# A change to a kernel

A Trainium2 kernel in raw Bass. Each change is traced through the code before it is run; then its result is given, and at the end why.

## The inputs

From the reference program:

~~~python
D_MODEL = 2048
BATCH = 1
SEQ = 512
DEPTH = 1
HEAD_DIM = 64
MIX_WIDTH = D_MODEL
NSA_HEADS = MIX_WIDTH // 2 // HEAD_DIM
NSA_KV_HEADS = NSA_HEADS // 4
NSA_GROUP = NSA_HEADS // NSA_KV_HEADS
SWA_HEADS = (MIX_WIDTH - NSA_HEADS * HEAD_DIM) // HEAD_DIM
SWA_KV_HEADS = SWA_HEADS // 8
SWA_GROUP = SWA_HEADS // SWA_KV_HEADS
CMP_LEN = 32
CMP_STRIDE = 16
CMP_HIDDEN = 4 * HEAD_DIM
SEL_BLOCK = 64
N_SEL = 16
NSA_WINDOW = 512
SWA_WINDOW = 128
NUM_BUCKETS = 32
REL_MAX_DISTANCE = 1024
N_BIAS_HEADS = NSA_HEADS + SWA_HEADS
D_FF = -(-8 * D_MODEL // (3 * 256)) * 256
QBLOCK = 128
RMS_EPS = 1e-5
NEG_INF = -1e30
FORCE_SCORE = 1e6
SPLIT_SIZES = (
    NSA_HEADS * HEAD_DIM,
    NSA_KV_HEADS * HEAD_DIM, NSA_KV_HEADS * HEAD_DIM,
    NSA_KV_HEADS * HEAD_DIM, NSA_KV_HEADS * HEAD_DIM,
    NSA_KV_HEADS * HEAD_DIM, NSA_KV_HEADS * HEAD_DIM,
    NSA_HEADS * 3,
    SWA_HEADS * HEAD_DIM,
    SWA_KV_HEADS * HEAD_DIM, SWA_KV_HEADS * HEAD_DIM,
)
def setup_inputs(seed: int = 0) -> dict:
    key = jax.random.key(seed)
    ks = jax.random.split(key, 18)
    f32 = jnp.float32
    nrm = lambda k, shape, s: jax.random.normal(k, shape, f32) * s
    return {
        "x": nrm(ks[0], (BATCH, SEQ, D_MODEL), 1.0),
        "rel_bias": nrm(ks[1], (NUM_BUCKETS, N_BIAS_HEADS), 0.5),
        "norm_mix": 1.0 + nrm(ks[2], (DEPTH, D_MODEL), 0.02),
        "norm_ffn": 1.0 + nrm(ks[3], (DEPTH, D_MODEL), 0.02),
        "w_in": nrm(ks[4], (DEPTH, D_MODEL, PROJ_WIDTH), D_MODEL ** -0.5),
        "b_in": nrm(ks[5], (DEPTH, PROJ_WIDTH), 0.02),
        "cmp_pos_k": nrm(ks[6], (DEPTH, CMP_LEN, HEAD_DIM), 0.1),
        "cmp_pos_v": nrm(ks[7], (DEPTH, CMP_LEN, HEAD_DIM), 0.1),
        "cmp_k_w1": nrm(ks[8], (DEPTH, CMP_LEN * HEAD_DIM, CMP_HIDDEN), (CMP_LEN * HEAD_DIM) ** -0.5),
        "cmp_k_w2": nrm(ks[9], (DEPTH, CMP_HIDDEN, HEAD_DIM), CMP_HIDDEN ** -0.5),
        "cmp_v_w1": nrm(ks[10], (DEPTH, CMP_LEN * HEAD_DIM, CMP_HIDDEN), (CMP_LEN * HEAD_DIM) ** -0.5),
        "cmp_v_w2": nrm(ks[11], (DEPTH, CMP_HIDDEN, HEAD_DIM), CMP_HIDDEN ** -0.5),
        "sinks": nrm(ks[12], (DEPTH, SWA_HEADS), 1.0),
        "w_out": nrm(ks[13], (DEPTH, MIX_WIDTH, D_MODEL), MIX_WIDTH ** -0.5),
        "w_gate": nrm(ks[14], (DEPTH, D_MODEL, D_FF), D_MODEL ** -0.5),
        "w_up": nrm(ks[15], (DEPTH, D_MODEL, D_FF), D_MODEL ** -0.5),
        "w_down": nrm(ks[16], (DEPTH, D_FF, D_MODEL), D_FF ** -0.5),
        "norm_final": 1.0 + nrm(ks[17], (D_MODEL,), 0.02),
    }
def setup_inputs(seed=0):
    import zlib
    import numpy as np
    out = dict(_drawn_inputs(seed))
    spreads = {}
    factors = {'norm_mix': 8.0,
     'norm_ffn': 4.053,
     'b_in': 2.941,
     'cmp_pos_k': 8.0,
     'sinks': 28.849,
     'norm_final': 8.004,
     'cmp_pos_v': 8.0}
    for name, (base, spread) in spreads.items():
        noise = np.random.default_rng([zlib.crc32(name.encode()), seed]).standard_normal(out[name].shape)
        drawn = base * np.exp(spread * noise) if base else spread * noise
        out[name] = __import__('jax').numpy.asarray(drawn.astype(out[name].dtype))
    for name, factor in factors.items():
        out[name] = (out[name] * factor).astype(out[name].dtype)
    return out
~~~

## The kernel

This version passes the check below. Parts that the changes do not touch are left out, as marked.

~~~python
import math
from contextlib import ExitStack
import numpy as np
import concourse.bass as bass
from concourse import mybir
F32 = mybir.dt.float32
F32R = mybir.dt.float32r
ALU = mybir.AluOpType
ACT = mybir.ActivationFunctionType
AX = mybir.AxisListType
P = 128
SEQ = 512
D_MODEL = 2048
HEAD_DIM = 64
NSA_HEADS = 16
# ... lines 16 to 25 left out
RMS_EPS = 1e-5
# ... lines 27 to 29 left out
TT = SEQ // P
N_CMP = (SEQ - CMP_LEN) // CMP_STRIDE + 1
UNIT_KT = 4
UNIT_COLS = 512
UNIT = UNIT_KT * UNIT_COLS
# ... lines 35 to 52 left out
MINI_RAW, MINI_RING = 4, 2
# ... lines 54 to 76 left out
HALF_COLS = UNIT_COLS // 2
HALF_KT = KT // 2
# ... lines 79 to 127 left out
    before = sum(16 for past in OUT_SLOTS for at in past.values() if at == slot)
# ... lines 129 to 238 left out
def build(nc, x, x_turned, vec_columns, row_bias, rel_turned, w_in, cmp_k_w1, cmp_k_w2, cmp_v_w1, cmp_v_w2,
# ... lines 240 to 245 left out
    with ExitStack() as ctx:
# ... lines 247 to 253 left out
        stats = sb("stats", [P, 4, 3, TT])
        valid = sb("valid", [P, 1])
        squares_by_row = sb("squares_by_row", [P, TT, 4])
# ... lines 257 to 360 left out
        def s_split(name, low):
            if name == "S3":
                return (act_lo if low else act_hi)[:, 0:HALF_KT, HALF_TOK:SEQ]
# ... lines 364 to 402 left out
        quarters_r = late[:, 2 * UNIT:3 * UNIT].rearrange(
# ... lines 404 to 411 left out
        h_last = late[:, 4 * UNIT:5 * UNIT].rearrange("p (f t a c) -> p f t a c", f=2, t=2, a=2)
# ... lines 413 to 417 left out
        def sums(name, half):
            at = PIECE_AT if name == "T2" else 0
            return half_of(x_plain, name, half, at).rearrange("p (q i c) -> p q i c", q=2, i=2)
        sum_11, sum_7, sum_3 = sums("T2", 1), sums("T3", 0), sums("T3", 1)
# ... lines 422 to 427 stand in the diff
        b_tile = vecs[:, 0:PROJ_TILES]
        g_mix = vecs[:, 32:32 + KT]
        g_ffn = vecs[:, 32 + KT:32 + 2 * KT]
        pos = [vecs[:, 64 + CMP_LEN * s:64 + CMP_LEN * (s + 1)] for s in range(2)]
# ... lines 432 to 539 left out
        g_final_in = sem("g_final_in")
        parts_made = sem("parts_made")
        rows_done = sem("rows_done")
        y_made = sem("y_made")
        out_squared = sem("out_squared")
        out_mean = sem("out_mean")
        out_root = sem("out_root")
        out_rstd = sem("out_rstd")
        z_made = sem("z_made")
        out_scaled = [sem(f"out_scaled{s}") for s in range(2)]
        out_saved = sem("out_saved")
# ... lines 551 to 559 left out
        def stack_sources(r):
# ... lines 561 to 566 left out
            for n, t in enumerate([K_B] if group_b else [K_S + kv // 2, K_W + kv // 2]):
                src = tile_of(t)[f:f + 64, :]
                k_hi = w_lo[:, slot, 2 * SEQ * n:2 * SEQ * n + SEQ]
                k_lo = w_lo[:, slot, 2 * SEQ * n + SEQ:2 * SEQ * (n + 1)]
# ... lines 571 to 574 left out
            for o in range(4):
                f = 64 * (o % 2)
                src = tile_of(q0 + o // 2)[f:f + 64, :]
                stack = w_hi[:, slot, SEQ * o:SEQ * (o + 1)]
                his.append((src, stack[f:f + 64, :], -SCALE))
                los.append((len(his), src, stack[f:f + 64, :], stack[64 - f:128 - f, :], -SCALE))
            return his, los
        def stack_part(r, part):
            ends = [0] + [stack_keys(r) + 2 * n for n in range(STACK_PARTS)]
            return ends[part], ends[part + 1]
        def last_bank(i, dq):
            return banks[4 * (i % 2) + dq]
        def ring(step):
            return (step + 1) % RING
        def unit_at(step):
            if step < N_IN:
                return IN_UNITS[step][2], IN_UNITS[step][4]
            return len(OUT_KTS[step - OUT0]), UNIT_COLS
        def out_raw(n):
            if n in (0, 2):
                return mini_raw[:, :, :].rearrange("p s c -> p (s c)")
            return raw[:, (2, 3)[n // 2], 0:UNIT_COLS * len(OUT_KTS[n])]
        def raw_unit(slot, kt=UNIT_KT, cols=UNIT_COLS):
# ... lines 598 to 602 left out
        def _(sp):
# ... lines 604 to 610 left out
            def load_x(c):
# ... lines 612 to 614 left out
                sp.dma_start(x_chunk[c % X_CHUNKS],
                             x_turned[UNIT_COLS * c:UNIT_COLS * (c + 1), :].rearrange(
# ... lines 617 to 695 left out
            def load_table(h):
# ... lines 697 to 699 left out
                sp.dma_start((tables if h < NSA_HEADS else tables_b)[:, h % 4, :],
                             bass.AP(bias_dram, h * P * BIAS_W + P - 1 + first,
                                     [[BIAS_W - 1, P], [1, SEQ - first]])).then_inc(table_sem(h), 16)
# ... lines 703 to 726 left out
            def load_out_quad(g, role):
                slot, k0 = OUT_SLOTS[g][role], HALF_K * (role[1] == "2")
                c0 = HALF_K * (role[2] == "2") + HALF_COLS * g
                sp.dma_start(out_quad(g, role).rearrange("p (t c) -> p t c", t=HALF_KT),
                             rows(w_out, k0, HALF_KT, c0, HALF_COLS)).then_inc(quad_in[slot], 16)
# ... lines 732 to 753 left out
            def load_quad(n, role):
                slot = QUAD_SLOT[n][role]
                if n < DOWN0:
# ... lines 757 to 759 left out
                    sp.dma_start(slot_flat(slot).rearrange("p (t c) -> p t c", t=HALF_KT),
                                 rows(w, k0, HALF_KT, c0, HALF_COLS)).then_inc(quad_in[slot], 16)
# ... lines 762 to 854 left out
            def load_unit(dq):
                slot = QUAD_SLOT[GROUPS][dq]
                sp.dma_start(slot_flat(slot).rearrange("p (t c) -> p t c", t=UNIT_KT),
                             rows(w_down, UNIT_COLS * LAST_BLOCK, UNIT_KT, UNIT_COLS * dq, UNIT_COLS))\
# ... lines 859 to 890 left out
                if more:
                    for r in range(3, 7):
                        sp.wait_ge(piece_done, P0[n] + 2 * r + 2)
                        load_h(chunk + 1, r)
# ... lines 895 to 907 stand in the diff
            nc.gpsimd.memset(valid[:, :], 1.0).then_inc(consts_made, 1)
            pool.wait_ge(consts_made, 2)
            nc.gpsimd.affine_select(out=ident[:, :], in_=ident[:, :], compare_op=ALU.not_equal,
                                    fill=1.0, base=0, pattern=[[-1, P]], channel_multiplier=1)\
              .then_inc(consts_made, 1)
            pool.wait_ge(consts_made, 3)
# ... lines 914 to 926 stand in the diff
                kt, cols = unit_at(step)
                if step == OUT0:
                    for part in (1, 2):
                        act.wait_ge(mini_in[part], 16 * (N_MINI // MINI_RAW + 2))
# ... lines 931 to 935 left out
                nc.scalar.activation(w_hi[:, ring(step), 0:kt * cols], src, ACT.Copy)\
                  .then_inc(hi_done, 1)
            def first_split_hi(t):
                act.wait_ge(first_in[t] if t < UNIT_KT - 1 else raw_in[0], 16)
                cols = slice(UNIT_COLS * t, UNIT_COLS * (t + 1))
                nc.scalar.activation(w_hi[:, ring(0), cols], raw[:, 0, cols], ACT.Copy)\
                  .then_inc(first_hi if t < UNIT_KT - 1 else hi_done, 1)
            def load_first(t):
                _, k, _, c0, n = IN_UNITS[0]
                act.dma_start(raw[:, 0, UNIT_COLS * t:UNIT_COLS * (t + 1)],
                              w_in[P * (k + t):P * (k + t + 1), c0:c0 + n])\
                  .then_inc(first_in[t] if t < UNIT_KT - 1 else raw_in[0], 16)
            def half_hi(n):
                act.wait_ge(raw_in[1] if n else w_half_in, 16)
                cols = slice(UNIT // 2 * n, UNIT // 2 * (n + 1))
                nc.scalar.activation(w_hi[:, ring(1), cols], raw[:, 1, cols], ACT.Copy)\
                  .then_inc(hi_done if n else first_hi, 1)
            def input_tile(k):
# ... lines 954 to 959 left out
                nc.scalar.activation(act_hi[:, k, :], x_raw(k), ACT.Copy, scale=g_mix[:, k:k + 1])\
                  .then_inc(act_hi_done, 1)
            def square_tile(k):
                if k >= 4:
                    act.wait_ge(square_added, k - 3)
                nc.scalar.activation(in_square[k % 4], x_raw(k), ACT.Square).then_inc(squared, 1)
            def mini_hi_of(m):
# ... lines 967 to 969 left out
                nc.scalar.activation(mini_hi[:, m % MINI_RING, :], mini_raw[:, m % MINI_RAW, :],
                                     ACT.Copy).then_inc(mini_hi_done, 1)
            def early_hi():
                act.wait_ge(mini_in[0], 16 * (N_MINI // MINI_RAW + 2))
                act.wait_ge(mini_done, N_MINI)
                nc.scalar.activation(mini_hi[:, :, :], mini_raw[:, 0:2, :], ACT.Copy)\
                  .then_inc(mini_hi_done, 1)
            def mini_bias(run):
                for t in range(read_before(run + 1) - read_before(run)):
# ... lines 979 to 981 left out
                    nc.scalar.activation(p, p, ACT.Identity, bias=b_tile[:, tile:tile + 1])\
                      .then_inc(mini_biased, 1)
            def root(n):
                act.wait_ge(mean_ready, 2 * n)
                nc.scalar.activation(square[0], sumsq, ACT.Sqrt).then_inc(root_ready, 1)
                nc.scalar.activation(root_r, mean_r, ACT.Sqrt).then_inc(root_ready, 1)
            def add_bias(g):
                for t in range(TT):
# ... lines 990 to 992 left out
                    nc.scalar.activation(p, p, ACT.Identity, bias=b_tile[:, tile:tile + 1])\
                      .then_inc(biased, 1)
            def stack_hi_of(r, part):
# ... lines 996 to 1008 left out
                for src, dst, scale in stack_sources(r)[0][first:last]:
                    nc.scalar.activation(dst, src, ACT.Copy, scale=scale).then_inc(stack_hi, 1)
# ... lines 1011 to 1056 left out
            def exps(x):
# ... lines 1058 to 1064 left out
                for i in range(TT):
# ... lines 1066 to 1068 left out
                    nc.scalar.activation(p, p, ACT.Exp, scale=-1.0, bias=stats[:, n % 4, 0, i:i + 1],
                                         accum_out=stats[:, n % 4, 1, i:i + 1]).then_inc(exped, 1)
                if kind == "b":
                    nc.scalar.activation(stats[:, n % 4, 2, :], stats[:, n % 4, 0, :], ACT.Exp,
                                         bias=sink_sb[:, 0, h - NSA_HEADS:h - NSA_HEADS + 1])\
                      .then_inc(exped, 1)
            def copies(x):
                kind, _ = ITEMS[x]
                act.wait_ge(first_transposed, x + 1)
                if kind == "c":
                    if PREVIOUS_C[x] is not None:
                        act.wait_ge(pv_done, PV_BEFORE[PREVIOUS_C[x]] + 1)
                    nc.scalar.activation(pcT, banks[T_AT[0]][:, :], ACT.Copy).then_inc(copied, 1)
# ... lines 1082 to 1087 left out
                for b, dst, cols in T_COPIES["b" if kind == "b" else "n"][0:2]:
                    dst_t = pT_of(x)[n % 4]
                    nc.scalar.activation(dst_t[:, dst:dst + cols], banks[T_AT[b]][:, 0:cols],
                                         ACT.Copy).then_inc(copied, 1)
# ... lines 1092 to 1095 left out
            def waiting_hi(t):
                act.wait_ge(mini_done, N_MINI - MINIS_PER_RUN + t // MINI_KT + 1)
                act.wait_ge(o_hi, output_of(t) + 1)
                nc.scalar.activation(act_hi[:, t, :], proj_q[:, t, :], ACT.Copy).then_inc(oa_hi, 1)
# ... lines 1100 to 1126 left out
            def s_hi_of(n):
# ... lines 1128 to 1131 left out
                nc.scalar.activation(s_split(name, 0), s_sum(name), ACT.Copy).then_inc(s_hi, 1)
            def out_piece_hi(g, k):
# ... lines 1134 to 1143 left out
                nc.scalar.activation(piece_hi(p), out_quad(g, role)[:, PIECE * part:PIECE * (part + 1)],
                                     ACT.Copy).then_inc(piece_hi_done, 1)
# ... lines 1146 to 1153 left out
            def square_row(g, i):
# ... lines 1155 to 1160 left out
                nc.scalar.activation(row_junk, x2_row(i, g), ACT.Square,
                                     accum_out=squares_by_row[:, i, g:g + 1]).then_inc(row_squared, 1)
# ... lines 1163 to 1187 left out
            def piece_hi_of(n, k):
# ... lines 1189 to 1205 left out
                nc.scalar.activation(piece_hi(p), piece_raw(n, k), ACT.Copy).then_inc(piece_hi_done, 1)
            def row_root_of(half):
                act.wait_ge(row_mean, half + 1)
                nc.scalar.activation(stats[:, 1, 0, 2 * half:2 * half + 2],
                                     stats[:, 0, 0, 2 * half:2 * half + 2], ACT.Sqrt)\
                  .then_inc(row_root, 1)
            def scale_rows(half):
                act.wait_ge(row_rstd, half + 1)
                act.wait_ge(x2_saved, 32 * 3)
                for i in (2 * half, 2 * half + 1):
                    rstd_i = stats[:, 0, 1, i:i + 1]
                    nc.scalar.activation(x2[:, i, 1024:1792], x2[:, i, 1024:1792], ACT.Copy,
                                         scale=rstd_i).then_inc(row_scaled[1], 1)
                    nc.scalar.activation(x2[:, i, 1792:2048], x2_last[:, i, 1, :], ACT.Copy,
                                         scale=rstd_i).then_inc(row_scaled[1], 1)
# ... lines 1221 to 1223 left out
            def raise_b(name):
                n = ("B21", "B12", "B22").index(name)
                kh = int(name[1]) - 1
                for t in range(HALF_KT):
                    act.wait_ge(turned, 4 * (n + 1) + t // 2 + 1)
                    nc.scalar.activation(x_full(name)[:, HALF_TOK * t:HALF_TOK * (t + 1)],
                                         turned_tile(name, t), ACT.Copy,
                                         scale=g_ffn[:, HALF_KT * kh + t:HALF_KT * kh + t + 1])\
# ... lines 1232 to 1298 left out
            def h_hi_of(block, j):
                if block == LAST_BLOCK:
# ... lines 1301 to 1303 left out
                    src, dst = quarter(f, t), h_last[:, f, t, :, :].rearrange("p a c -> p (a c)")
# ... lines 1305 to 1320 left out
                nc.scalar.activation(dst, src, ACT.Copy).then_inc(h_hi_done, 1)
            def copy_p1(n):
# ... lines 1323 to 1325 left out
                nc.scalar.activation(u_sum[n % 2], banks[4 * (n % 2)][:, :], ACT.Copy)\
# ... lines 1327 to 1353 left out
            def unit_hi_of(dq):
                slot = QUAD_SLOT[GROUPS][dq]
                act.wait_ge(quad_in[slot], arrived(GROUPS, dq))
                if dq:
                    act.wait_ge(piece_done, P0[LAST_DOWN] + 4 * dq)
                nc.scalar.activation(last_hi[dq], slot_flat(slot), ACT.Copy).then_inc(unit_hi, 1)
            for n in range(DOWN0, GROUPS):
                for k in range(14):
                    piece_hi_of(n, k)
                    if n == DOWN0 and k in (0, 2, 5):
                        h_hi_of(LAST_BLOCK, (0, 2, 5).index(k) + 1)
                    if n == LAST_DOWN and k in (9, 11):
# ... lines 1366 to 1388 stand in the diff
            def then(ins):
                chain[0] += 1
                ins.then_inc(dve_chain, 1)
                dve.wait_ge(dve_chain, chain[0])
# ... lines 1393 to 1400 left out
            def add_square(k, n):
# ... lines 1402 to 1405 left out
                else:
                    dve.wait_ge(square_added, n)
                    nc.vector.tensor_tensor(sumsq, sumsq, sq, ALU.add).then_inc(square_added, 1)
            def first_split_lo(t):
# ... lines 1410 to 1415 left out
                cols = slice(UNIT_COLS * t, UNIT_COLS * (t + 1))
# ... lines 1417 to 1419 left out
            def half_lo(n):
# ... lines 1421 to 1424 left out
                cols = slice(UNIT // 2 * n, UNIT // 2 * (n + 1))
# ... lines 1426 to 1428 left out
            def input_tile(k):
                dve.wait_ge(act_hi_done, k + 1)
                nc.vector.scalar_tensor_tensor(act_lo[:, k, :], x_raw(k),
                                               g_mix[:, k:k + 1], act_hi[:, k, :].bitcast(F32),
                                               ALU.mult, ALU.subtract).then_inc(act_lo_done, 1)
            def newton(mean, root_of, y, t, made=None, count=1):
                then(nc.vector.reciprocal(y, root_of))
                then(nc.vector.tensor_tensor(t, y, y, ALU.mult))
                then(nc.vector.tensor_tensor(t, t, mean, ALU.mult))
                then(nc.vector.tensor_scalar(t, t, -0.5, 1.5, ALU.mult, ALU.add))
                if made is None:
                    then(nc.vector.tensor_tensor(y, y, t, ALU.mult))
                else:
                    nc.vector.tensor_tensor(y, y, t, ALU.mult).then_inc(made, 1)
                    dve.wait_ge(made, count)
            def mean_square(bank, n):
                dve.wait_ge(sum_ready, n)
                dve.wait_ge(square_added, KT * n)
                nc.vector.tensor_scalar(mean_r, SETS[1][1][:, 0:TT], 1.0 / D_MODEL, RMS_EPS, ALU.mult,
                                        ALU.add).then_inc(mean_ready, 1)
                dve.wait_ge(mean_ready, 1)
                nc.vector.tensor_scalar(sumsq, bank[:, :], 1.0 / D_MODEL, RMS_EPS, ALU.mult, ALU.add)\
                  .then_inc(mean_ready, 1)
            def rstd_of(n):
                dve.wait_ge(mean_ready, 2 * n)
                dve.wait_ge(root_ready, 2 * n)
                newton(sumsq, square[0], rstd, square[1])
# ... lines 1456 to 1466 left out
            def scale_rows(g):
                dve.wait_ge(row_bias_in, 32)
                tile, biases = (V_S, row_biases[0]) if g == 2 else (V_W, row_biases[1])
                for j in range(TT):
# ... lines 1471 to 1478 left out
                    nc.vector.scalar_tensor_tensor(
                        dst, bank[:, 2 * P:2 * P + n], r, biases[:, 2 * P:2 * P + n],
                        ALU.mult, ALU.add).then_inc(bank_read, 1)
# ... lines 1482 to 1491 left out
            def mini_out(run):
                dve.wait_ge(mini_done, run_end(run))
                for t in range(read_before(run + 1) - read_before(run)):
                    nc.vector.tensor_tensor(tile_of(MINI_RUNS[run][1] + t), banks[mini_bank(run, t)][:, :],
                                            rstd, ALU.mult).then_inc(mini_read, 1)
# ... lines 1497 to 1519 left out
            nc.vector.tensor_scalar(rel_t, rel_rows, -1.0, None, ALU.mult).then_inc(rel_read, 1)
# ... lines 1521 to 1661 left out
            def normalise(x):
                kind, h = ITEMS[x]
                if kind == "c":
# ... lines 1665 to 1672 left out
                    nc.vector.tensor_tensor(p, p, rec.unsqueeze(3).to_broadcast([P, TT, 2, 32]),
                                            ALU.mult).then_inc(normed, 1)
# ... lines 1675 to 1809 left out
            def add_rest(g, n):
# ... lines 1811 to 1817 left out
                nc.vector.tensor_tensor(r, r, out_u, ALU.add).then_inc(rest_added, 1)
# ... lines 1819 to 1896 left out
            def row_mean_of(half):
                mean = stats[:, 0, 0, 2 * half:2 * half + 2]
# ... lines 1899 to 1903 left out
            def scale_rows(half):
                mean, y, t = (stats[:, 0, m, 2 * half:2 * half + 2] for m in range(3))
# ... lines 1906 to 1948 left out
            def gate_or_up(n, f, t):
                block, up = divmod(n, 2)
                if up:
                    done = 3 * block + {(1, 1): 0, (0, 1): 1, (1, 0): 2}[f, t]
                    if done:
                        dve.wait_ge(h_made, done)
# ... lines 1955 to 1968 left out
            def c22(n):
                dve.wait_ge(piece_done, P0[n] + 10)
                dve.wait_ge(v_made, OUT_GROUPS - 1 + n)
                nc.vector.tensor_tensor(gate_or_up(n, 1, 1), v_sum, banks[4 * (n % 2) + 3][:, :],
                                        ALU.add).then_inc(c22_made, 1)
            def c12(n):
                dve.wait_ge(piece_done, P0[n] + 12)
                nc.vector.tensor_tensor(gate_or_up(n, 0, 1), v_sum, banks[4 * (n % 2) + 1][:, :],
                                        ALU.add).then_inc(c12_made, 1)
            def c21(n):
                dve.wait_ge(piece_done, P0[n] + 14)
                nc.vector.tensor_tensor(gate_or_up(n, 1, 0), u_sum[n % 2],
                                        banks[4 * (n % 2) + 3][:, :], ALU.add).then_inc(c21_made, 1)
# ... lines 1982 to 2130 left out
            def add_product(n, e):
# ... lines 2132 to 2141 left out
                for i in range(2):
                    if chunk == 0 and e < 2:
                        last = nc.vector.tensor_copy(dst[:, q, i, :], banks[first + i][:, :])
                    else:
                        last = nc.vector.tensor_tensor(dst[:, q, i, :], dst[:, q, i, :],
                                                       banks[first + i][:, :], ALU.add)
                last.then_inc(p_added, 1)
            def unit_lo_of(dq):
                dve.wait_ge(unit_hi, dq + 1)
                nc.vector.tensor_tensor(last_lo[dq], slot_flat(QUAD_SLOT[GROUPS][dq]),
                                        last_hi[dq].bitcast(F32), ALU.subtract).then_inc(unit_lo, 1)
            def flat(t):
                return t.rearrange("p q i c -> p (q i c)")
            def add_sums(dst, a):
                nc.vector.tensor_tensor(flat(dst), flat(dst), flat(a), ALU.add).then_inc(parts_made, 1)
# ... lines 2157 to 2191 left out
            dve.wait_ge(parts_made, 1)
            dve.wait_ge(p_added, 7 * (LAST_DOWN - DOWN0) + 6)
            add_sums(sum_3, sum_5)
            add_product(LAST_DOWN, 6)
# ... lines 2196 to 2208 stand in the diff
                    if i == 0 and dq == 3:
# ... lines 2210 to 2230 stand in the diff
                     before=None):
                if step >= 2:
                    pe.wait_ge(lo_done, step + 1 + per * i)
                wh = w_hi[:, ring(step), 0:kt * cols].rearrange("p (t c) -> p t c", t=kt)
                wl = w_lo[:, ring(step), 0:kt * cols].rearrange("p (t c) -> p t c", t=kt)
                for t in range(kt):
                    if before is not None:
                        before(t)
                    if step == 0 and t == 0:
                        for c in range(cols // P):
                            cs = slice(P * c, P * (c + 1))
                            nc.tensor.matmul(dst[c][:, :], wh[:, t, cs], x_hi(t), start=True, stop=False)
                        pe.wait_ge(act_lo_done, 1)
                        for c in range(cols // P):
                            cs = slice(P * c, P * (c + 1))
                            nc.tensor.matmul(dst[c][:, :], wh[:, t, cs], x_lo(t), start=False, stop=False)
                        pe.wait_ge(first_lo, 1)
                        for c in range(cols // P):
                            cs = slice(P * c, P * (c + 1))
                            nc.tensor.matmul(dst[c][:, :], wl[:, t, cs], x_hi(t), start=False, stop=False)
                        continue
                    for c in range(cols // P):
                        cs = slice(P * c, P * (c + 1))
                        start, stop = first and t == 0, last and t == kt - 1
                        nc.tensor.matmul(dst[c][:, :], wh[:, t, cs], x_lo(t), start=start, stop=False)
                        nc.tensor.matmul(dst[c][:, :], wl[:, t, cs], x_hi(t), start=False, stop=False)
                        done = nc.tensor.matmul(dst[c][:, :], wh[:, t, cs], x_hi(t), start=False,
                                                stop=stop)
                done.then_inc(unit_done, 1)
            def act_unit(step, k0, dst, kt=UNIT_KT, cols=UNIT_COLS, i=0, per=0, before=None):
                unit(step, lambda t: act_hi[:, k0 + t, :], lambda t: act_lo[:, k0 + t, :], dst,
                     k0 == 0, k0 + kt == KT, i, per, kt, cols, before)
            def row_unit(step, k0, kt, dst, n):
                pe.wait_ge(lo_done, step + 1)
                wh = w_hi[:, ring(step), 0:kt * n].rearrange("p (t c) -> p t c", t=kt)
                wl = w_lo[:, ring(step), 0:kt * n].rearrange("p (t c) -> p t c", t=kt)
                for t in range(kt):
                    for j in range(TT):
                        toks, bank = slice(P * j, P * (j + 1)), dst[j][:, 0:n]
                        nc.tensor.matmul(bank, act_lo[:, k0 + t, toks], wh[:, t, :],
                                         start=k0 + t == 0, stop=False)
                        nc.tensor.matmul(bank, act_hi[:, k0 + t, toks], wl[:, t, :],
                                         start=False, stop=False)
                        done = nc.tensor.matmul(bank, act_hi[:, k0 + t, toks], wh[:, t, :],
                                                start=False, stop=k0 + t == KT - 1)
                done.then_inc(unit_done, 1)
# ... lines 2277 to 2456 left out
            def out_tile(i, kt):
                if kt in MINI_KTS:
                    wh, wl = mini_hi[:, kt, :], mini_lo[:, kt, :]
                else:
                    n = next(n for n, kts in enumerate(OUT_KTS) if kt in kts)
                    at = UNIT_COLS * OUT_KTS[n].index(kt)
                    wh, wl = (w[:, ring(OUT0 + n), at:at + UNIT_COLS] for w in (w_hi, w_lo))
# ... lines 2464 to 2468 left out
            def out_unit(n):
                pe.wait_ge(oa_lo, split_by(OUT_KTS[n]))
                pe.wait_ge(lo_done, OUT0 + n + 1)
                for i in range(TT):
                    if n == 0 and i in EARLY_BANK:
                        continue
                    for kt in MINI_KTS + OUT_KTS[0][2:] + OUT_KTS[0][:2] if n == 0 else OUT_KTS[n]:
                        done = out_tile(i, kt)
                done.then_inc(unit_done, 1)
# ... lines 2478 to 2491 left out
            def out_piece(g, k):
# ... lines 2493 to 2518 left out
                wh, wl = (w.rearrange("p (t c) -> p t c", c=HALF_COLS) for w in (piece_hi(p), piece_lo(p)))
                for t in range(4):
                    for i in range(2):
# ... lines 2522 to 2528 left out
                        done = nc.tensor.matmul(dst, ah, wh[:, t, :], start=False,
                                                stop=part == 1 and t == 3, skip_group_check=True)
                done.then_inc(piece_done, 1)
            def mini(m):
# ... lines 2533 to 2536 left out
                wh, wl = (w[:, m % MINI_RING, :].rearrange("p (t c) -> p t c", t=kts)
                          for w in (mini_hi, mini_lo))
                for t in range(kts):
                    for c in range(cols):
# ... lines 2541 to 2545 left out
                        done = nc.tensor.matmul(dst[:, :], wh[:, t, cs], act_hi[:, kt, :],
                                                start=False, stop=kt == KT - 1)
                done.then_inc(mini_done, 1)
# ... lines 2549 to 2592 left out
            def first_piece(k, x, half, first, last):
                f = (0, 1, 0, 1)[k // 2]
                wh, wl = (w.rearrange("p (t c) -> p t c", c=HALF_COLS) for w in (piece_hi(P0[0] + k), piece_lo(P0[0] + k)))
                for t in range(4):
                    cols = slice(PIECE * (k % 2) + HALF_TOK * t, PIECE * (k % 2) + HALF_TOK * (t + 1))
                    for a in range(2):
# ... lines 2599 to 2605 left out
                        done = nc.tensor.matmul(dst, wh[:, t, cs], x_hi(x)[:, cols], start=False,
# ... lines 2607 to 2634 left out
            def product(n, e, bank, start):
                x = X_OPERAND[PRODUCTS[e]]
                for part in range(2):
# ... lines 2638 to 2641 left out
                    wh, wl = (w.rearrange("p (t c) -> p t c", c=HALF_COLS)
                              for w in (piece_hi(p), piece_lo(p)))
                    for t in range(4):
                        cols = slice(PIECE * part + HALF_TOK * t, PIECE * part + HALF_TOK * (t + 1))
                        for a in range(2):
# ... lines 2647 to 2652 left out
                            done = nc.tensor.matmul(dst, wh[:, t, cs], x_hi(x)[:, cols], start=False,
                                                    stop=part == 1 and t == 3, skip_group_check=True)
                    done.then_inc(piece_done, 1)
# ... lines 2656 to 2682 left out
            def row_product(n, e, first, start):
# ... lines 2684 to 2687 left out
                for part in range(2):
                    p = P0[n] + 2 * e + part
                    pe.wait_ge(piece_lo_done, p + 1)
                    wh, wl = (w.rearrange("p (t c) -> p t c", c=UNIT_COLS)
                              for w in (piece_hi(p), piece_lo(p)))
                    for t in range(2):
                        for i in range(2):
                            toks, dst = slice(P * i, P * (i + 1)), banks[first + i]
                            h_hi, h_lo = (h_operand(r)[:, s, 2 * part + t, toks] for s in range(2))
                            nc.tensor.matmul(dst[:, :], h_lo, wh[:, t, :],
                                             start=start and part == 0 and t == 0, stop=False,
                                             skip_group_check=True)
                            nc.tensor.matmul(dst[:, :], h_hi, wl[:, t, :], start=False, stop=False,
                                             skip_group_check=True)
                            done = nc.tensor.matmul(dst[:, :], h_hi, wh[:, t, :], start=False,
                                                    stop=part == 1 and t == 1, skip_group_check=True)
                    done.then_inc(piece_done, 1)
# ... lines 2705 to 2734 left out
            def last_down(i, dq):
                wh, wl = (w.rearrange("p (t c) -> p t c", t=4) for w in (last_hi[dq], last_lo[dq]))
                toks = slice(P * (i % 2), P * (i % 2 + 1))
                for t in range(4):
                    h_hi = h_last[:, t // 2, i // 2, t % 2, toks]
                    h_lo = quarters_r[:, t // 2, i // 2, t % 2, toks]
                    nc.tensor.matmul(last_bank(i, dq)[:, :], h_lo, wh[:, t, :], start=t == 0, stop=False)
                    nc.tensor.matmul(last_bank(i, dq)[:, :], h_hi, wl[:, t, :], start=False, stop=False)
# ... lines 2743 to 2748 stand in the diff
                if i == 1:
                    pe.wait_ge(p_added, 7 * (GROUPS - DOWN0))
                if i >= 2:
                    pe.wait_ge(y_made, 4 * (i - 1))
# ... lines 2753 to 2759 stand in the diff
    vecs = np.zeros((P, P), np.float32)
    b_in = np.asarray(inputs["b_in"])[0]
    for c0, n, tile in BIAS_RUNS:
        vecs[:, tile:tile + n // P] = b_in[c0:c0 + n].reshape(n // P, P).T
# ... lines 2764 to 2789 left out
~~~

## The check

Each version is built for the chip and then run in the instruction-level simulator with its race detector on. The run must end, and the outputs must be finite and agree with the reference within bounds. A version can fail by a data race, a semaphore race, a deadlock, NaN or inf, wrong values, a read of memory that it has not written, or a refusal by the build. The simulator fills memory that was never written with NaN and refuses most reads of bytes that still belong to an earlier tile. The race detector takes semaphore waits and drains, with what follows from them, as order. Queue order serves between TensorE's matmuls and transposes, except in the row-tile case below; on another engine it does not order a compute instruction's write after an earlier compute instruction's read, whatever the distance. It also counts as data races, when nothing orders them, two engines on one PSUM bank and 32-partition quadrant, reads included; two matmuls from different row tiles of one tiling mode into one bank and quadrant; and two Pool instructions in which different Q7 cores both read or both write the same 16 partitions, the cores being counted from each operand's start partition. A wait on an engine's compute instruction covers its earlier compute instructions. Most reads of SBUF or PSUM bytes last written under another tensor's name are refused, padding included.

## Change 1, to the kernel above

~~~diff
--- before.py
+++ after.py
@@ -422,6 +422,12 @@
         sum_4, sum_u, sum_5 = sums("B22", 0), sums("B22", 1), sums("T4", 0)
         y_junk = half_of(x_plain, "T2", 0, 0)
         y_rows = [[sum_11, sum_3], [sum_4, sum_7]]
+        def y_quarter(i, half, q):
+            return y_rows[i // 2][half][:, q, i % 2, :]
+        def out_quarter(half, q):
+            return out[P * (TT - 1):SEQ, :].rearrange("p (q h c) -> p q h c", q=2, h=2)[:, q, half, :]
+        row_part = [stats[:, 1, 2, i:i + 1] for i in range(TT)]
+        row_last = [squares_by_row[:, i, 3:4] for i in range(TT - 1)] + [stats[:, 1, 1, 0:1]]
         g_final = quad(LAST_DOWN, "B22")
         last_hi = [late[:, 3 * UNIT:4 * UNIT]] + [half_of(xc, *H_HOME[r], 0) for r in (0, 2, 4)]
         last_lo = [half_of(xc, "T4", 1, 0)] + [half_of(xc, *H_HOME[r], 0) for r in (1, 3, 5)]
@@ -895,13 +901,19 @@
             sp.wait_ge(piece_lo_done, P0[LAST_DOWN] + 12)
             sp.dma_start(g_final, bass.AP(norm_final.tensor, norm_final.offset,
                                           [[0, P], [1, D_MODEL]])).then_inc(g_final_in, 16)
-            for i in range(TT):
+            for i in range(TT - 1):
                 for half in range(2):
                     sp.wait_ge(out_scaled[half], i + 1)
                     sp.dma_start(out[P * i:P * (i + 1), :].rearrange(
                         "p (q h c) -> p q h c", q=2, h=2)[:, :, half, :],
                                  y_rows[i // 2][half][:, :, i % 2, :]).then_inc(out_saved, 16)
-            sp.wait_ge(out_saved, 16 * 2 * TT)
+            def save_last(half, q):
+                sp.wait_ge(out_scaled[half], TT + q)
+                sp.dma_start(out_quarter(half, q), y_quarter(TT - 1, half, q)).then_inc(out_saved, 16)
+            save_last(1, 0)
+            save_last(0, 0)
+            save_last(1, 1)
+            sp.wait_ge(out_saved, 16 * (2 * TT + 2))
         @block.gpsimd
         def _(pool):
             nc.gpsimd.memset(ident[:, :], 0.0).then_inc(consts_made, 1)
@@ -914,13 +926,13 @@
             nc.gpsimd.affine_select(out=valid[:, :], in_=valid[:, :], compare_op=ALU.is_ge,
                                     fill=0.0, base=-(CMP_LEN - 1), pattern=[[0, 1]],
                                     channel_multiplier=1).then_inc(consts_made, 1)
+            pool.wait_ge(g_final_in, 16)
             for i in range(TT):
-                for q in range(2):
-                    y = y_rows[i // 2][0][:, q, i % 2, :]
-                    pool.wait_ge(g_final_in, 16)
-                    pool.wait_ge(out_squared, 4 * i + 2 * q + 1)
-                    nc.gpsimd.tensor_tensor(y, y, g_final[:, 1024 * q:1024 * q + 512], ALU.mult)\
-                      .then_inc(z_made, 1)
+                for dq in (0, 1, 2) if i == TT - 1 else (0, 2):
+                    y = y_quarter(i, dq % 2, dq // 2)
+                    pool.wait_ge(out_squared, 4 * i + dq + 1)
+                    nc.gpsimd.tensor_tensor(y, y, g_final[:, UNIT_COLS * dq:UNIT_COLS * (dq + 1)],
+                                            ALU.mult).then_inc(z_made, 1)
         @block.scalar
         def _(act):
             def split_hi(step, i=0, per=0):
@@ -1366,23 +1378,50 @@
                         unit_hi_of((k - 9) // 2)
             unit_hi_of(2)
             unit_hi_of(3)
-            for i in range(TT):
+            def square_quarter(i, dq):
+                act.wait_ge(y_made, 4 * i + dq + 1)
+                if i:
+                    act.wait_ge(out_squared, 4 * i + dq - 3)
+                nc.scalar.activation(
+                    y_junk[:, UNIT_COLS * dq:UNIT_COLS * (dq + 1)], y_quarter(i, dq % 2, dq // 2),
+                    ACT.Square, accum_out=squares_by_row[:, i, dq:dq + 1]).then_inc(out_squared, 1)
+            def square_half(n):
+                act.wait_ge(y_made, 4 * TT + n)
+                act.wait_ge(out_squared, 4 * (TT - 1))
+                cols = slice(HALF_COLS * n, HALF_COLS * (n + 1))
+                nc.scalar.activation(
+                    y_junk[:, 3 * UNIT_COLS:4 * UNIT_COLS][:, cols], y_quarter(TT - 1, 1, 1)[:, cols],
+                    ACT.Square,
+                    accum_out=row_last[TT - 1] if n else squares_by_row[:, TT - 1, 3:4])\
+                  .then_inc(out_squared, 1)
+            def row_root_of(i):
+                act.wait_ge(out_squared, 4 * i + (5 if i == TT - 1 else 4))
+                act.wait_ge(out_mean, i + 1)
+                nc.scalar.activation(stats[:, 1, 0, i:i + 1], row_last[i], ACT.Sqrt,
+                                     scale=1.0 / D_MODEL, bias=row_part[i]).then_inc(out_root, 1)
+            for i in range(TT - 1):
                 for dq in range(4):
-                    act.wait_ge(y_made, 4 * i + dq + 1)
-                    if i:
-                        act.wait_ge(out_squared, 4 * i + dq - 3)
-                    nc.scalar.activation(
-                        y_junk[:, UNIT_COLS * dq:UNIT_COLS * (dq + 1)],
-                        y_rows[i // 2][dq % 2][:, dq // 2, i % 2, :], ACT.Square,
-                        accum_out=squares_by_row[:, i, dq:dq + 1]).then_inc(out_squared, 1)
-                act.wait_ge(out_mean, i + 1)
-                nc.scalar.activation(stats[:, 1, 0, i:i + 1], stats[:, 0, 0, i:i + 1], ACT.Sqrt)\
-                  .then_inc(out_root, 1)
+                    square_quarter(i, dq)
+                row_root_of(i)
                 act.wait_ge(out_rstd, i + 1)
                 act.wait_ge(z_made, 2 * i + 2)
                 y = y_rows[i // 2][0][:, :, i % 2, :]
                 nc.scalar.activation(y, y, ACT.Copy, scale=stats[:, 0, 1, i:i + 1])\
                   .then_inc(out_scaled[0], 1)
+            i = TT - 1
+            for dq in range(3):
+                square_quarter(i, dq)
+            square_half(0)
+            square_half(1)
+            row_root_of(i)
+            act.wait_ge(out_rstd, TT)
+            act.wait_ge(z_made, 2 * TT + 1)
+            for q in range(2):
+                y = y_quarter(i, 0, q)
+                nc.scalar.activation(y, y, ACT.Copy, scale=stats[:, 0, 1, i:i + 1])\
+                  .then_inc(out_scaled[0], 1)
+            act.wait_ge(out_scaled[0], TT + 1)
+            act.dma_start(out_quarter(0, 1), y_quarter(i, 0, 1)).then_inc(out_saved, 16)
         @block.vector
         def _(dve):
             chain = [0]
@@ -2196,13 +2235,42 @@
             unit_lo_of(3)
             def y_of(i, dq):
                 dve.wait_ge(rows_done, 4 * i + dq + 1)
-                y = y_rows[i // 2][dq % 2][:, dq // 2, i % 2, :]
+                y = y_quarter(i, dq % 2, dq // 2)
                 nc.vector.tensor_tensor(y, y, last_bank(i, dq)[:, :], ALU.add).then_inc(y_made, 1)
-            for i in range(TT):
-                mean, rows_rstd, t = (stats[:, 0, m, i:i + 1] for m in range(3))
+            def y_half(n):
+                dve.wait_ge(rows_done, 4 * TT + n)
+                cols = slice(HALF_COLS * n, HALF_COLS * (n + 1))
+                y = y_quarter(TT - 1, 1, 1)[:, cols]
+                nc.vector.tensor_tensor(y, y, last_bank(TT - 1, 3)[:, cols], ALU.add).then_inc(y_made, 1)
+            def row_part_of(i, parts):
+                dve.wait_ge(out_squared, 4 * i + parts)
+                then(nc.vector.tensor_reduce(row_part[i], squares_by_row[:, i, 0:parts], AX.X, ALU.add))
+                nc.vector.tensor_scalar(row_part[i], row_part[i], 1.0 / D_MODEL, RMS_EPS, ALU.mult,
+                                        ALU.add).then_inc(out_mean, 1)
+            def row_rstd_of(i):
+                mean, y, t = (stats[:, 0, m, i:i + 1] for m in range(3))
+                dve.wait_ge(out_squared, 4 * i + (5 if i == TT - 1 else 4))
+                dve.wait_ge(out_mean, i + 1)
+                then(nc.vector.scalar_tensor_tensor(mean, row_last[i], 1.0 / D_MODEL, row_part[i],
+                                                    ALU.mult, ALU.add))
+                dve.wait_ge(out_root, i + 1)
+                then(nc.vector.reciprocal(y, stats[:, 1, 0, i:i + 1]))
+                then(nc.vector.scalar_tensor_tensor(t, y, mean, y, ALU.mult, ALU.mult))
+                then(nc.vector.tensor_scalar(t, t, -0.5, 1.5, ALU.mult, ALU.add))
+                nc.vector.tensor_tensor(y, y, t, ALU.mult).then_inc(out_rstd, 1)
+                dve.wait_ge(out_rstd, i + 1)
+                return y
+            def scaled(i, q, rows_rstd):
+                y = y_quarter(i, 1, q)
+                cols = slice(1024 * q + 512, 1024 * q + 1024)
+                return nc.vector.scalar_tensor_tensor(y, y, rows_rstd, g_final[:, cols],
+                                                      ALU.mult, ALU.mult)
+            for i in range(TT - 1):
                 for dq in range(4):
                     if i == 0 and dq == 1:
                         dve.wait_ge(parts_made, 2)
+                    if dq == 3:
+                        row_part_of(i, 3)
                     y_of(i, dq)
                     if i == 0 and dq == 1:
                         add_sums(sum_7, sum_5)
@@ -2210,21 +2278,23 @@
                         dve.wait_ge(p_added, 7 * (GROUPS - DOWN0))
                         add_sums(sum_4, sum_u)
                         dve.wait_ge(parts_made, 4)
-                dve.wait_ge(out_squared, 4 * i + 4)
-                then(nc.vector.tensor_reduce(mean, squares_by_row[:, i, :], AX.X, ALU.add))
-                nc.vector.tensor_scalar(mean, mean, 1.0 / D_MODEL, RMS_EPS, ALU.mult, ALU.add)\
-                  .then_inc(out_mean, 1)
-                dve.wait_ge(out_mean, i + 1)
-                dve.wait_ge(out_root, i + 1)
-                newton(mean, stats[:, 1, 0, i:i + 1], rows_rstd, t, out_rstd, i + 1)
+                rows_rstd = row_rstd_of(i)
                 dve.wait_ge(g_final_in, 16)
                 dve.wait_ge(y_made, 4 * i + 4)
-                for q in range(2):
-                    y = y_rows[i // 2][1][:, q, i % 2, :]
-                    cols = slice(1024 * q + 512, 1024 * q + 1024)
-                    last = nc.vector.scalar_tensor_tensor(y, y, rows_rstd, g_final[:, cols],
-                                                          ALU.mult, ALU.mult)
-                last.then_inc(out_scaled[1], 1)
+                scaled(i, 0, rows_rstd)
+                scaled(i, 1, rows_rstd).then_inc(out_scaled[1], 1)
+            i = TT - 1
+            for dq in range(3):
+                y_of(i, dq)
+            y_half(0)
+            row_part_of(i, 4)
+            y_half(1)
+            rows_rstd = row_rstd_of(i)
+            dve.wait_ge(z_made, 2 * i + 2)
+            y = y_quarter(i, 1, 0)
+            nc.vector.tensor_scalar(y, y, rows_rstd, None, ALU.mult).then_inc(out_scaled[1], 1)
+            dve.wait_ge(y_made, 4 * TT + 1)
+            scaled(i, 1, rows_rstd).then_inc(out_scaled[1], 1)
         @block.tensor
         def _(pe):
             def unit(step, x_hi, x_lo, dst, first, last, i=0, per=0, kt=UNIT_KT, cols=UNIT_COLS,
@@ -2743,6 +2813,17 @@
                     done = nc.tensor.matmul(last_bank(i, dq)[:, :], h_hi, wh[:, t, :], start=False,
                                             stop=t == 3)
                 done.then_inc(rows_done, 1)
+            def last_half(n):
+                wh, wl = (w.rearrange("p (t c) -> p t c", t=4)[:, :, HALF_COLS * n:HALF_COLS * (n + 1)]
+                          for w in (last_hi[3], last_lo[3]))
+                dst = last_bank(TT - 1, 3)[:, HALF_COLS * n:HALF_COLS * (n + 1)]
+                for t in range(4):
+                    h_hi = h_last[:, t // 2, 1, t % 2, P:2 * P]
+                    h_lo = quarters_r[:, t // 2, 1, t % 2, P:2 * P]
+                    nc.tensor.matmul(dst, h_lo, wh[:, t, :], start=t == 0, stop=False)
+                    nc.tensor.matmul(dst, h_hi, wl[:, t, :], start=False, stop=False)
+                    done = nc.tensor.matmul(dst, h_hi, wh[:, t, :], start=False, stop=t == 3)
+                done.then_inc(rows_done, 1)
             pe.wait_ge(h_lo_done, 7 * LAST_BLOCK + 4)
             pe.wait_ge(p_added, 7 * (LAST_DOWN - DOWN0) + 3)
             for i in range(TT):
@@ -2753,7 +2834,11 @@
                 for dq in range(4):
                     if i == 0:
                         pe.wait_ge(unit_lo, dq + 1)
-                    last_down(i, dq)
+                    if (i, dq) == (TT - 1, 3):
+                        last_half(0)
+                        last_half(1)
+                    else:
+                        last_down(i, dq)
 _INS = ["x", "x_turned", "vec_columns", "row_bias", "rel_turned", "w_in", "cmp_k_w1", "cmp_k_w2", "cmp_v_w1",
         "cmp_v_w2", "sinks", "w_out", "w_gate", "w_up", "w_down", "norm_final"]
 def laid_out(inputs):
~~~

### Trace

1. The diff, hunk by hunk.
- Names: `y_quarter`, `out_quarter`; `row_part` = `stats[:, 1, 2, i]`; `row_last` = `squares_by_row[:, i, 3:4]`, with `stats[:, 1, 1, 0:1]` for i=3.
- SP: rows 0 to 2 are stored as before, row 3 as quarters; the final `out_saved` wait becomes 16*(2*4+2)=160.
- Pool: the wait on `g_final_in` is hoisted; row 3 gets a third product (dq=1).
- ACT: row 3's last square is split in two; the root takes `scale` and `bias=row_part[i]`; row 3 is scaled in two quarters, and ACT issues one store.
- DVE: `row_part_of`, `row_rstd_of`, `y_half`, `scaled` replace the mean and newton code.
- PE: `last_half(n)` writes columns 256n to 256n+256 of `last_bank(3, 3)`; row 3 makes five `rows_done` increments instead of four.

2. SP and stores. Rows 0 to 2 give 6 DMAs. `save_last` gives 3, ACT gives 1. That is 10 * 16 = 160, matching the wait. `out_scaled[1]` counts 3 after rows 0 to 2, then 4 and 5, so `save_last(1, 0)` at 4 and `save_last(1, 1)` at 5 are both met. `out_scaled[0]` also reaches 4 and 5; `save_last(0, 0)` waits 4 and ACT's own DMA waits `TT + 1` = 5. Is a store able to start before its quarter is written? For (1, 0) the fourth increment is the `tensor_scalar` on that same quarter. For (0, 0) it is q=0 of the two-step loop. Both closed.

3. Pool. `out_squared` goes 4 per row through row 2; for the quarters that Pool takes, row 3's included, row i, quarter dq is at 4i+dq+1. Row 0 waits 1 and 3, row 1 waits 5 and 7, row 3 waits 13, 14, 15. `z_made` is 6 after row 2, then 7, 8, 9. ACT waits `2 * TT + 1` = 9 and DVE waits `2 * i + 2` = 8, which is the dq=1 product. DVE then scales `y_quarter(i, 1, 0)`, the quarter that Pool has multiplied by g, with no further g. g is applied once per quarter: dq 0, 1, 2 on Pool, dq 3 in `scaled(i, 1, ...)`. The operands are SBUF halves, so Pool touches no PSUM. Closed.

4. ACT against DVE for deadlock, row 0. DVE makes `y_made` 1, 2, 3, then `row_part_of(0, 3)` waits `out_squared` 3, which needs only `y_made` 3. DVE then does `y_of(0, 3)`, ACT squares it (4), `row_root_of(0)` waits `out_mean` 1, which is already made. DVE in `row_rstd_of` waits `out_squared` 4 and `out_root` 1. No cycle. Rows 1 and 2 repeat with offsets of 4.

5. Row 3, same question. DVE makes `y_made` 13 to 15, `y_half(0)` makes 16. `square_half(0)` waits 16+0=16, giving `out_squared` 16. `row_part_of(3, 4)` waits 12+4=16: met. `y_half(1)` makes 17, `square_half(1)` waits 17 and gives `out_squared` 17. Both `row_root_of(3)` and `row_rstd_of(3)` wait 12+5=17. `out_mean` 4, `out_root` 4 and `out_rstd` 4 follow. No cycle.

6. Arithmetic. `row_part` = (sum of the first parts)/2048 + eps. The mean is `row_last`/2048 + `row_part`, and the root is sqrt(`row_last`/2048 + `row_part`) by scale and bias: the same quantity. For row 3 the parts are columns 0 to 3, column 3 holding the first half, and `stats[:, 1, 1, 0]` the second. t = (1/r * mean) * 1/r, then 1.5 - 0.5t, then times y: the Newton step as before. Each dependent DVE step goes through `then`; the `out_mean` wait covers the `row_part` write. Values close.

7. Does ACT's write of column 3 meet DVE's reduction? In rows 0 to 2 the reduction takes `[:, i, 0:3]`, columns disjoint from the later write. In row 3 it takes 0:4 after `out_squared` 16, and `square_half(1)` writes to `stats[:, 1, 1, 0]`, disjoint. The ACT root reads `stats[:, 1, 2, i]` after `out_mean`. Closed.

8. PE. `last_bank(3, 3)` = `banks[4 * 1 + 3]` = banks[7]. Its earlier user is row 1's dq=3; for i=3 PE waits `y_made` 8, which covers DVE's read of it. Each half's chain starts with `start=t == 0`. The second start clears the bits of the whole bank but not the data, and the first half's chain has already ended, so its sums stay. Operand widths are 256 on both sides. Values in the bank are right.

9. PE against DVE on banks[7]. `rows_done` is 12 after rows 0 to 2, 15 after row 3's dq 0 to 2, 16 after `last_half(0)` and 17 after `last_half(1)`. `y_half(0)` does `dve.wait_ge(rows_done, 4 * TT + n)`, so 16, and reads `last_bank(TT - 1, 3)[:, 0:256]`. At that value `last_half(1)`'s twelve matmuls into banks[7], columns 256 to 512, are next in PE's queue. Is there anything that holds them until that read is done? The call site is `last_half(0)` then `last_half(1)`, with no wait between. Inside `last_half` there is no wait at all; the last one on PE is `y_made` 8 at the head of row 3. In the other direction, DVE's read waits for 16, not 17. So neither access is ordered with the other.

10. Do disjoint columns save it? The Trainium skill's PSUM page says two engines on one bank and 32-partition quadrant collide, at disjoint columns as well, and asks for guards by bank and quadrant. Both sides cover all 128 partitions: the stationary operand is 128 tokens wide and the read is of all rows. The check counts this pair as a data race. It is also likely to overlap in time, since the read is released just as the second half's matmuls stream.

11. Remaining places. `y_half(1)` waits 17 and is ordered after all PE work. DVE's last scale of quarter 3 waits `y_made` 17, and ACT's reads of it are covered by `out_squared` 17. ACT's squares write `y_junk` columns 1536 to 2048 after `out_squared` 12. Operands are fp32, or float32r for the matmul inputs, and legal for their engines.

12. Weighing. Counts, values and SBUF order hold, and nothing blocks the run before the tail. The one fault is the unguarded pair on banks[7]: `last_half(1)` writing while `y_half(0)` reads, ordered on no schedule. The forecast is a data race in the form of a PSUM bank conflict.

Verdict before the run: it fails with a data race (chance of passing: 4 in 100).

### Result

The version failed with a data race.

~~~text
PsumBankConflict: PSUM bank conflict (core 0): DVE READ(bank7) and the earlier PE WRITE(bank7) both use PSUM bank 7, partitions 0-31, and nothing orders them: the earlier instruction is PE instruction #13353 and engine DVE is only synchronized with PE instructions through #13341.
Prior Instruction I-23427 :  PE Matmult out=[dt.float32@bank7_set+256:[[512, 128], [1, 256]]] in=[dt.float32r@x_B21_set+1792:[[4224, 128], [1, 256]], dt.float32r@late_set+10112:[[10240, 128], [1, 128]]] start_tensor_calc=False stop_tensor_calc=True tile_size=(128, 128) tile_position=(0, 0)  update:S[rows_done]++1
Current Instruction I-8488 : DVE TensorTensor wait:S[rows_done]>=16 out=[dt.float32@x_plain_T3_set+1536:[[4224, 128], [1, 256]]] in=[dt.float32@x_plain_T3_set+1536:[[4224, 128], [1, 256]], dt.float32@bank7_set:[[512, 128], [1, 256]]] op=AluOpType.add  update:S[y_made]++1
~~~

## Trying a fix

Steps 9 and 10 found it: PE #13353 is the last matmul of `last_half(1)`, writing bank7+256, while the DVE TensorTensor waits only for `rows_done>=16`, which orders it through #13341. A second bank, `banks[0]`, separates them without holding `last_half(1)` behind `y_half(0)`, but needs `y_made` 9 first.

~~~diff
--- before.py
+++ after.py
@@ -591,4 +591,6 @@
         def last_bank(i, dq):
             return banks[4 * (i % 2) + dq]
+        def half_bank(n):
+            return last_bank(TT - 2, 0) if n else last_bank(TT - 1, 3)
         def ring(step):
             return (step + 1) % RING
@@ -2242,5 +2244,5 @@
                 cols = slice(HALF_COLS * n, HALF_COLS * (n + 1))
                 y = y_quarter(TT - 1, 1, 1)[:, cols]
-                nc.vector.tensor_tensor(y, y, last_bank(TT - 1, 3)[:, cols], ALU.add).then_inc(y_made, 1)
+                nc.vector.tensor_tensor(y, y, half_bank(n)[:, cols], ALU.add).then_inc(y_made, 1)
             def row_part_of(i, parts):
                 dve.wait_ge(out_squared, 4 * i + parts)
@@ -2817,5 +2819,5 @@
                 wh, wl = (w.rearrange("p (t c) -> p t c", t=4)[:, :, HALF_COLS * n:HALF_COLS * (n + 1)]
                           for w in (last_hi[3], last_lo[3]))
-                dst = last_bank(TT - 1, 3)[:, HALF_COLS * n:HALF_COLS * (n + 1)]
+                dst = half_bank(n)[:, HALF_COLS * n:HALF_COLS * (n + 1)]
                 for t in range(4):
                     h_hi = h_last[:, t // 2, 1, t % 2, P:2 * P]
@@ -2837,4 +2839,5 @@
                     if (i, dq) == (TT - 1, 3):
                         last_half(0)
+                        pe.wait_ge(y_made, 4 * (TT - 2) + 1)
                         last_half(1)
                     else:
~~~

`y_half(0)` keeps banks[7]; `last_half(1)` and `y_half(1)` use banks[0]. Its previous reader is `y_of(2, 0)`, whose increment is `y_made` 9, so the new wait orders the overwrite. That read needs only `rows_done` 9, already issued on PE, so no cycle forms. All counts stay the same, and `y_half(1)` still waits for 17. The remaining risk is a later race that the conflict hid in the altered tail; the printed waits there appear complete. Chance of passing: 90 in 100.

The patched version passed the check.

The run confirms that the conflict is gone and that none hid behind it; the patched version was not run on a chip. The patch cures the fault and keeps the split. The second half now also waits for `y_made` 9, where row 3 waited for 8. "That read needs only `rows_done` 9" is false: in DVE's queue `y_of(2, 0)` also follows row 1's waits, such as `out_squared` 8 and `out_root` 2. None needs a later PE instruction.

## Why change 1 failed

The rule, stated by the check and by the PSUM page of the Trainium skill, goes by bank and quadrant, so disjoint columns do not help. Before the change `last_down(3, 3)` made the whole bank with one increment, so the wait for 16 covered every write.

A chip would be harmed when the two overlap: the skill page measured `PSUM_COLLISION` (status 1004), with readers mostly getting wrong data. Whether the two overlap in this kernel was not tried on a chip.

The trace in hindsight. The forecast was right. Steps 9 and 10 decided it and hold: the first found the unordered pair, the second supplied the rule on disjoint columns. Recounted, the 10 stores for 160, `z_made` 8 and 9, and `out_squared` 17 also hold. Step 6 says too broadly that each dependent DVE step goes through `then`: the last Newton product, `y` times `t`, is guarded by `out_rstd`, which `row_rstd_of` waits for before the value is used. The failing run confirms the conflict only; the patched version, which keeps the rest of the tail, supports the closures on counts, Newton values and deadlock in steps 2 to 7.

To carry over. When one PSUM bank's result is split so that a reader starts on the first part, check that the later matmuls go to another bank or another quadrant, or wait for that read, or that the read waits for them. If they go to another bank, check that they wait for its earlier reader.
